# A change to a kernel

A Trainium2 kernel in raw Bass. Each change is traced through the code before it is run; then its result is given, and at the end why.

## The inputs

From the reference program:

~~~python
D_MODEL = 2048
BATCH = 1
SEQ = 256
DEPTH = 1
CHUNK = 64
EPS = 1e-6
M_HEADS = 8
M_HEAD_DIM = D_MODEL // M_HEADS
M_WIDTH = M_HEADS * M_HEAD_DIM
M_CONV = 4
A_HEADS = 8
A_QK_DIM = D_MODEL // (2 * A_HEADS * 2) * 2
A_V_DIM = 2 * A_QK_DIM
A_QK_WIDTH = A_HEADS * 2 * A_QK_DIM
A_WIDTH = A_HEADS * A_V_DIM
Q_BLOCK = 128
ALIBI_SLOPES = 2.0 ** (-8.0 * np.arange(1, A_HEADS + 1) / A_HEADS)
D_FF = 5632
FF_CONV = 3
IN_SIZES = (2 * M_WIDTH,
            M_WIDTH,
            M_WIDTH,
            2 * M_HEADS,
            A_QK_WIDTH,
            A_QK_WIDTH,
            A_WIDTH,
            2 * D_MODEL)
IN_TOTAL = int(sum(IN_SIZES))
IN_SPLITS = [int(s) for s in np.cumsum(IN_SIZES)[:-1]]
kernel_name = 'hybrid_mlstm_diffattn_convffn'
_drawn_inputs = setup_inputs
def setup_inputs(seed: int = 0) -> dict:
    key = jax.random.key(seed)
    ks = jax.random.split(key, 24)
    f32 = jnp.float32
    def nrm(k, shape, scale):
        return jax.random.normal(k, shape, f32) * scale
    def gain(k, n):
        return 1.0 + nrm(k, (DEPTH, n), 0.02)
    b_i = nrm(ks[3], (DEPTH, M_HEADS), 0.1)
    b_f = jnp.linspace(3.0, 6.0, M_HEADS, dtype=f32)[None, :] + nrm(ks[4], (DEPTH, M_HEADS), 0.1)
    return {
        'x': nrm(ks[0], (BATCH, SEQ, D_MODEL), 1.0),
        'g_pre_mix': gain(ks[1], D_MODEL),
        'w_in': nrm(ks[2], (DEPTH, D_MODEL, IN_TOTAL), D_MODEL ** -0.5),
        'b_gates': jnp.concatenate([b_i, b_f], axis=-1),
        'm_conv_w': nrm(ks[5], (DEPTH, M_CONV, 2 * M_WIDTH), M_CONV ** -0.5),
        'm_conv_b': nrm(ks[6], (DEPTH, 2 * M_WIDTH), 0.02),
        'm_head_norm': gain(ks[7], M_WIDTH),
        'lambda_q1': nrm(ks[8], (DEPTH, A_QK_DIM), 0.1),
        'lambda_k1': nrm(ks[9], (DEPTH, A_QK_DIM), 0.1),
        'lambda_q2': nrm(ks[10], (DEPTH, A_QK_DIM), 0.1),
        'lambda_k2': nrm(ks[11], (DEPTH, A_QK_DIM), 0.1),
        'a_head_norm': gain(ks[12], A_WIDTH),
        'w_branch_m': nrm(ks[13], (DEPTH, M_WIDTH, D_MODEL), M_WIDTH ** -0.5),
        'w_branch_a': nrm(ks[14], (DEPTH, A_WIDTH, D_MODEL), A_WIDTH ** -0.5),
        'w_out': nrm(ks[15], (DEPTH, D_MODEL, D_MODEL), D_MODEL ** -0.5),
        'g_post_mix': gain(ks[16], D_MODEL),
        'g_pre_ffn': gain(ks[17], D_MODEL),
        'w_up': nrm(ks[18], (DEPTH, D_MODEL, 2 * D_FF), D_MODEL ** -0.5),
        'ffn_conv_w': nrm(ks[19], (DEPTH, FF_CONV, 2 * D_FF), FF_CONV ** -0.5),
        'ffn_conv_b': nrm(ks[20], (DEPTH, 2 * D_FF), 0.02),
        'w_down': nrm(ks[21], (DEPTH, D_FF, D_MODEL), D_FF ** -0.5),
        'g_post_ffn': gain(ks[22], D_MODEL),
    }
def setup_inputs(seed=0):
    import zlib
    import numpy as np
    out = dict(_drawn_inputs(seed))
    spreads = {}
    factors = {'m_conv_b': 8.0,
     'm_head_norm': 6.09,
     'a_head_norm': 4.23,
     'g_post_mix': 3.504,
     'g_pre_ffn': 3.415,
     'ffn_conv_b': 3.428,
     'g_post_ffn': 4.887}
    for name, (base, spread) in spreads.items():
        noise = np.random.default_rng([zlib.crc32(name.encode()), seed]).standard_normal(out[name].shape)
        drawn = base * np.exp(spread * noise) if base else spread * noise
        out[name] = __import__('jax').numpy.asarray(drawn.astype(out[name].dtype))
    for name, factor in factors.items():
        out[name] = (out[name] * factor).astype(out[name].dtype)
    return out
~~~

## The kernel

This version passes the check below. Parts that the changes do not touch are left out, as marked.

~~~python
from contextlib import ExitStack
import numpy as np
import concourse.bass as bass
from concourse import mybir
F32 = mybir.dt.float32
F32R = mybir.dt.float32r
ALU = mybir.AluOpType
ACT = mybir.ActivationFunctionType
AX_X = mybir.AxisListType.X
ds = bass.ds
P = 128
T = 256
TB = T // P
D = 2048
KT = D // P
HEADS = 8
HD = D // HEADS
QKD = 128
DFF = 5632
FT = DFF // P
CHUNK = 64
V_PITCH = HD + 4
AT_TWO, AT_ONE, AT_LAST, AT_ALL = V_PITCH, P + 4, 2 * V_PITCH, 2 * V_PITCH + 2 * (P + 4)
EPS = 1e-6
LAM_INIT = 0.2
SCALE_A = float(QKD) ** -0.5
M_Q, M_K, M_V, M_O = 0, D, 2 * D, 3 * D
M_IF = 4 * D
A_Q = M_IF + 2 * HEADS
A_K, A_V, G_M, G_A = A_Q + D, A_Q + 2 * D, A_Q + 3 * D, A_Q + 4 * D
RING = 4
UNIT = 1024
PITCH = UNIT + 32
LOOKAHEAD = 3
UNITS_CHUNK = KT // 2
TURNS_MIX, U_MIX = 4, 8 * UNITS_CHUNK
TURNS_BR, U_BR = 4, 3 * UNITS_CHUNK
TURNS_OUT, U_OUT = KT // 4, 8
TURNS_UP, U_UP = DFF // 512, 2 * UNITS_CHUNK
TURNS_DOWN, U_DOWN = FT // 4, 8
BASE_MIX = 0
BASE_BR = BASE_MIX + TURNS_MIX * U_MIX
BASE_OUT = BASE_BR + TURNS_BR * U_BR
BASE_UP = BASE_OUT + TURNS_OUT * U_OUT
BASE_DOWN = BASE_UP + TURNS_UP * U_UP
UNITS = BASE_DOWN + TURNS_DOWN * U_DOWN
def away(u):
    return u % RING * PITCH
def level_h(u):
    return u % RING * PITCH + (-16 if u % 2 else 16)
def level_ks(u):
    return u % RING * PITCH + (0 if u % 2 else 32)
def home_mix(u):
    return level_h(u) if u % U_MIX // UNITS_CHUNK in (2, 5) else away(u)
C_ID, C_GPM, C_GMH, C_GAH, C_GPF = 0, 128, 144, 160, 176
C_GBI, C_GBF = 192, 193
C_MCW, C_MCB = 194, 322
C_FCW, C_FCB = 354, 618
C_ALL = 706
C_WITH_GATES = C_ALL + KT * 2 * HEADS
C_EARLY = 144
F_ROW, LO_ROW = 32, 64
X_MS, X_RS, S_MS, S_RS = 0, 6, 8, 13
HALF = D // 2
PIECES = ((0, 0, HALF), (0, HALF, HALF), (1, 0, HALF), (1, HALF, HALF // 2), (1, HALF + HALF // 2, HALF // 2))
PIECES_EARLY = (0, 1, 3)
ROW_PIECES = ((0, 0, HALF), (0, HALF, HALF)) + tuple((1, c, HALF // 2) for c in range(0, D, HALF // 2))
QUARTER = D // 4
PIECES_OF = [[i for i, p in enumerate(PIECES) if p[0] == b] for b in range(TB)]
ROW_PIECES_OF = [[i for i, p in enumerate(ROW_PIECES) if p[0] == b] for b in range(TB)]
X1_PIECES = ((0, 0, HALF), (0, HALF, HALF), (1, 0, T), (1, T, T)) + tuple((1, c, HALF // 2) for c in range(HALF // 2, D, HALF // 2))
X_PIECES = ((0, 2), (2, 4), (4, 8), (8, 12), (12, 16))
S_ALIBI, S_TRI, S_SLOPE, S_ALL = 0, 384, 512, 520
def shape_constants():
    c = np.zeros((P, S_ALL), np.float32)
    q = P + np.arange(P)[:, None]
    k = np.arange(T)[None, :]
    late = np.where(k // CHUNK <= q // CHUNK, -np.abs(q - k), -1e30)
    c[:, S_ALIBI:S_ALIBI + P] = late[:, P:]
    c[:, S_ALIBI + P:S_ALIBI + P + T] = late
    s, t = np.arange(P)[:, None], np.arange(P)[None, :]
    c[:, S_TRI:S_TRI + P] = np.where(s <= t, 0.0, -1e30)
    c[:, S_SLOPE:S_SLOPE + HEADS] = 2.0 ** (-8.0 * np.arange(1, HEADS + 1) / HEADS) / SCALE_A
    return c
def channel_rows(a):
    gate_bias = np.zeros((2, P), np.float32)
    gate_bias[0, 0:HEADS] = a["b_gates"][0, 0:HEADS]
    gate_bias[1, 0:HEADS] = a["b_gates"][0, HEADS:]
    rows = [np.eye(P, dtype=np.float32)]
    rows += [a[n].reshape(-1, P) for n in ("g_pre_mix", "m_head_norm", "a_head_norm", "g_pre_ffn")]
    rows += [gate_bias] + [a[n].reshape(-1, P) for n in ("m_conv_w", "m_conv_b", "ffn_conv_w", "ffn_conv_b")]
    gates = a["w_in"][0][:, M_IF:M_IF + 2 * HEADS].reshape(KT, P, 2 * HEADS).transpose(1, 0, 2).reshape(P, -1)
    by_channel = np.concatenate([np.concatenate(rows).T, gates], axis=1)
    tiles = a["x"][0].reshape(TB, P, KT, P).transpose(1, 2, 0, 3)
    x_pieces = [tiles[:, k0:k1] for k0, k1 in X_PIECES]
    return np.ascontiguousarray(np.concatenate([m.ravel() for m in (by_channel, *x_pieces)]).reshape(P, -1))
def build_layer(nc, x, w_in, w_branch_m, w_branch_a, w_out, g_post_mix, w_up, w_down, g_post_ffn,
# ... lines 98 to 109 left out
    rows_dram = nc.dram_tensor("rows_dram", [3, HEADS, T], F32, kind="Internal").ap()
    ctx = ExitStack()
    with ctx:
        def sb(name, shape, dt=F32, stack=ctx):
            return stack.enter_context(nc.sbuf_tensor(name, shape, dt))
        def sem(name):
            return ctx.enter_context(nc.semaphore(name))
# ... lines 117 to 120 left out
        h = sb("h", [P, 2 * KT * T + 16], F32R)
        h_hi, h_lo = (h[:, i * KT * T:(i + 1) * KT * T].rearrange("p (k t) -> p k t", t=T) for i in range(2))
        chan = sb("chan", [P, C_ALL])
        shp = sb("shp", [P, S_ALL])
        stat = sb("stat", [P, 16])
        terms = sb("terms", [P, 3, 4])
        rs_row = chan[:, C_FCW:C_FCW + T]
        ident = chan[:, C_ID:C_ID + P]
        mix = ExitStack()
        gm = sb("gm", [P, KT, T], stack=mix)
# ... lines 131 to 147 left out
        on = sb("on", [P, TB, 2, HD], stack=heads)
# ... lines 149 to 165 left out
        x1 = sb("x1", [P, TB, D])
        act = sb("act", [P, FT, T])
        gpost = sb("gpost", [P, 1, D])
        gap = sb("gap", [P, 5 * KT * T - TB * D - FT * T - D])
        up_row, up_reps = gap[:, 0:T], gap[:, T:2 * T]
        xn = sb("xn", [P, TB, D])
        gate = xn[:, 0, :].rearrange("p (t c) -> p t c", c=T)
        poly = xn[:, 1, :].rearrange("p (t c) -> p t c", c=T)
        ps = ctx.enter_context(nc.psum_tensor("ps", [P, 8, 512], F32))
        raw_loaded = [sem(f"raw_loaded{i}") for i in range(RING)]
        first_loaded = sem("first_loaded")
        raw_free = sem("raw_free")
        hi_done = sem("hi_done")
        lo_done = raw_free
        pe_done = sem("pe_done")
        x_loaded = [sem(f"x_loaded{i}") for i in range(len(X_PIECES))]
        zero_tile = sem("zero_tile")
        chan_loaded = sem("chan_loaded")
        tables_loaded = sem("tables_loaded")
        wif_loaded = sem("wif_loaded")
        lam_loaded = sem("lam_loaded")
        chan_ready = sem("chan_ready")
        x_ms = sem("x_ms")
        x_sum = sem("x_sum")
        x_rs = sem("x_rs")
        h_psum = sem("h_psum")
        h_hi_done = sem("h_hi_done")
        first_hi = sem("first_hi")
        first_lo = sem("first_lo")
        h_done = sem("h_done")
        wif_h = sem("wif_h")
        wif_ready = sem("wif_ready")
        gates_psum = sem("gates_psum")
        gates_lo = sem("gates_lo")
        gates_sb = sem("gates_sb")
        gates_log = sem("gates_log")
        wif_zero = sem("wif_zero")
        pool_step = sem("pool_step")
        gate_io2 = sem("gate_io2")
        gates_ready = sem("gates_ready")
        lam_dots = sem("lam_dots")
        lam_exp = sem("lam_exp")
        lam_ready = sem("lam_ready")
        rs_rep = sem("rs_rep")
        rs_psum = sem("rs_psum")
        rs_ready = sem("rs_ready")
        read_qk = sem("read_qk")
        read_v = sem("read_v")
        read_dve = sem("read_dve")
        read_og = sem("read_og")
        read_gm = sem("read_gm")
        og_ready = sem("og_ready")
        gm_ready = sem("gm_ready")
        conv_bias = sem("conv_bias")
        conv_sum = sem("conv_sum")
# ... lines 221 to 283 left out
        def tile_bank(k):
            return 2 if k == 0 else (3, 4, 5, 6, 7, 2, 3, 4)[k // 2]
        def early_bank(k):
            return 7 if k == 0 else (2, 3, 4, 5, 6, 7, 4, 5)[k // 2]
        def early_place(k):
            return ps[:, early_bank(k), k % 2 * T:k % 2 * T + T]
        rs_tiles = rs_row.unsqueeze(1).broadcast_to([P, 4, T])
# ... lines 291 to 294 left out
        def two_blocks(at):
            return at[:, 0:2 * AT_TWO].rearrange("p (j c) -> p j c", j=2)[:, :, 0:2 * P]
        def last_block(at):
            return at[:, AT_LAST:AT_ALL].rearrange("p (j c) -> p j c", j=2)[:, :, 0:P]
        def block(at, j, part):
            c = AT_LAST + j * AT_ONE if part == 2 else j * AT_TWO + part * P
            return at[:, c:c + P]
# ... lines 302 to 309 left out
        def ends_group(k):
            return k == 0 or k % 2 == 1
        def begins_group(k):
            return k == 1 or k % 2 == 0
        def groups_with(count, k):
            return count // KT * 9 + (k + 1 if k < 2 else k // 2 + 2)
        def piece(tensor, i):
            b, c0, n = PIECES[i]
            return tensor[:, b, c0:c0 + n]
        def row_piece(tensor, i, pieces=ROW_PIECES):
            b, c0, n = pieces[i]
            return tensor[:, b, c0:c0 + n]
        def ps_piece(i):
            b, c0, n = PIECES[i]
            return ps[:, 4 * b + c0 // 512:4 * b + (c0 + n) // 512, :].rearrange("p b c -> p (b c)")
        def rows_place(u, by_halves):
            return (u % 4, u // 4) if by_halves else (u // 2, u % 2)
        def last_split(u):
            if u < RING:
                return w_hi[:, level_ks(u):level_ks(u) + UNIT], w_lo[:, level_ks(u):level_ks(u) + UNIT]
            return h_units[0][:, u % RING, :], h_units[1][:, u % RING, :]
        def next_tile(u, first, last):
            if first:
                return {5: 4, 6: 5, 7: 6}.get(u)
            if last:
                return {0: 3}.get(u)
            return u // 2 + 3 if u % 2 == 0 else None
        def units_done(n):
            return n + 1 + RING
        @program.sync
        def _(sp):
            def load(n, slot, dst_src):
                sp.wait_ge(raw_free, n + 1)
                dst, src = dst_src
                sp.dma_start(dst, src).then_inc(raw_loaded[slot], 16)
            def chunk_unit(u, view, col):
                k = 2 * (u % UNITS_CHUNK)
                return raw[:, u % RING, :].rearrange("p (k c) -> p k c", k=2), view[:, k:k + 2, ds(col, 512)]
# ... lines 348 to 363 left out
            def load_x(i):
                k0, k1 = X_PIECES[i]
                sp.dma_start(gm[:, k0:k1, :], x_pieces[i]).then_inc(x_loaded[i], 16)
# ... lines 367 to 375 left out
            def mix_loads(turn, skip):
                for c, base in enumerate((A_Q, A_K, A_V, M_Q, M_K, M_V, M_O, G_M)):
                    for i in range(UNITS_CHUNK):
                        u = c * UNITS_CHUNK + i
                        if u >= skip:
                            load(turn * U_MIX + (u - U_MIX), u % RING, chunk_unit(u, w_in_v, turn * 512 + (base - 512)))
# ... lines 382 to 400 left out
        def _(pool):
            steps = [0]
            def then(ins):
                steps[0] += 1
                ins.then_inc(pool_step, 1)
                pool.wait_ge(pool_step, steps[0])
            def root(out_ap, in_ap, eps):
                n = out_ap.shape[1]
                nc.gpsimd.tensor_tensor(out_ap, in_ap, terms[:, eps, 0:n], ALU.add)
                pool.drain()
                return nc.gpsimd.tensor_tensor(out_ap, out_ap, terms[:, 0, 0:n], ALU.pow)
# ... lines 412 to 418 left out
            PADS = 128
# ... lines 420 to 423 left out
            def inverse_root(b, column, ready, count, out_column, done):
                pool.wait_ge(ready, count)
                nc.gpsimd.tensor_tensor(stat[:, out_column + b:out_column + b + 1], stat[:, column:column + 1],
                                        terms[:, 0, 0:1], ALU.pow).then_inc(done, 1)
# ... lines 428 to 446 left out
            then(nc.gpsimd.tensor_scalar(F, F, -40.0, None, ALU.max))
            then(nc.gpsimd.tensor_scalar(src[:, PADS:], src[:, PADS:], -1.0, None, ALU.mult))
            def root_a(g):
                pool.wait_ge(a_ss, g + 1)
                root(ss[:, 4:8], ss[:, 0:4], 1).then_inc(a_rs, 1)
            def root_m(g):
                pool.wait_ge(m_d2, g + 1)
                pool.wait_ge(m_ss, g + 1)
                den = den2[:].rearrange("p j b -> p (j b)")
                nc.gpsimd.tensor_tensor(den, den, terms[:, 1, :], ALU.mult)
                pool.drain()
                nc.gpsimd.tensor_tensor(ss[:, 8:12], ss[:, 8:12], den, ALU.add)
                pool.drain()
                root(ss[:, 12:16], ss[:, 8:12], 2).then_inc(m_rs, 1)
            root_a(0)
# ... lines 462 to 482 left out
        def _(scalar):
            def copy(out_ap, in_ap, scale=1.0):
                return nc.scalar.activation(out_ap, in_ap, ACT.Copy, scale=scale)
            def split(n4, n, slot, at):
                scalar.wait_ge(raw_loaded[slot], n4 * 16 + 16)
                scalar.wait_ge(pe_done, n + 1)
                copy(w_hi[:, at:at + UNIT], raw[:, slot, :]).then_inc(hi_done, 1)
            def split_ahead(turn, per_turn, base, u, home):
                u += LOOKAHEAD
                split(turn * (per_turn // RING) + (base + u) // RING, turn * per_turn + (base + u), u % RING, home(u))
            def banks(lo, n, k):
                return ps[:, lo:lo + n, :].rearrange("p b (t c) -> p (b t) c", c=k)
            def norm_tiles(count, gain, between):
                for k in range(KT):
                    if k in between:
                        between[k]()
                    if begins_group(k):
                        scalar.wait_ge(h_psum, groups_with(count, k))
                    ins = copy(h_hi[:, k, :], ps[:, tile_bank(k), k % 2 * T:k % 2 * T + T],
                               scale=chan[:, gain + k:gain + k + 1])
                    if ends_group(k):
                        ins.then_inc(h_hi_done, 1)
            def split_first(c, done):
                if c:
                    scalar.wait_ge(raw_loaded[0], 16)
                at = away(0) + c
                copy(w_hi[:, at:at + 512], raw[:, 0, c:c + 512]).then_inc(done, 1)
            def squares(src, i, place, scratch, column, done):
                b, c0, n = place
                nc.scalar.activation(scratch[:, b * D + c0:b * D + c0 + n], src, ACT.Square, scale=float(D) ** -0.5,
                                     accum_out=stat[:, column + i:column + i + 1]).then_inc(done, 1)
            scalar.dma_start(chan[:, 0:C_EARLY], by_channel[:, 0:C_EARLY]).then_inc(chan_loaded, 16)
            def early_tile(k):
                if begins_group(k):
                    scalar.wait_ge(h_psum, groups_with(0, k))
                ins = copy(h_hi[:, k, :], early_place(k), scale=chan[:, C_GPM + k:C_GPM + k + 1])
                if ends_group(k):
                    ins.then_inc(h_hi_done, 1)
            def row_squares(b, half):
                for i in range(len(X_PIECES)):
                    if X_PIECES[i][0] < (half + 1) * KT // 2 and X_PIECES[i][1] > half * KT // 2:
                        scalar.wait_ge(x_loaded[i], 16)
                k0 = half * KT // 2
                nc.scalar.activation(ha_hi[:, k0:k0 + KT // 2, b * P:(b + 1) * P], gm[:, k0:k0 + KT // 2, b * P:(b + 1) * P],
                                     ACT.Square, scale=float(D) ** -0.5,
                                     accum_out=stat[:, X_MS + 2 * b + half:X_MS + 2 * b + half + 1]).then_inc(x_ms, 1)
            def wif_high():
                scalar.wait_ge(wif_loaded, 16)
                scalar.wait_ge(wif_zero, 1)
                copy(hm_hi[:, :, 0:HEADS], wif_raw[:, :, 0:HEADS])
                copy(hm_hi[:, :, F_ROW:F_ROW + HEADS], wif_raw[:, :, HEADS:]).then_inc(wif_h, 1)
            scalar.wait_ge(zero_tile, 1)
            copy(kT[:, 2, 0:P], zeros)
            scalar.wait_ge(chan_loaded, 16)
            early_tile(0)
            scalar.wait_ge(first_loaded, 16)
            scalar.wait_ge(pe_done, 1)
            split_first(0, first_hi)
            early_tile(1)
            split_first(512, hi_done)
            early_tile(2)
            early_tile(3)
            for u in range(1, RING):
                split(0, u, u, away(u))
                if u == 1:
                    row_squares(0, 0)
                if u < 3:
                    early_tile(2 * u + 2)
                    early_tile(2 * u + 3)
            row_squares(1, 0)
            scalar.dma_start(chan[:, C_EARLY:C_FCW], by_channel[:, C_EARLY:C_FCW]).then_inc(chan_loaded, 16)
            scalar.dma_start(shp[:], consts).then_inc(tables_loaded, 16)
            lams = on[:].rearrange("p a b c -> p (a b c)")
            scalar.dma_start(lams[:, 0:4 * QKD], lambdas.partition_broadcast(P)).then_inc(lam_loaded, 16)
            def gate_rows():
                scalar.wait_ge(gates_psum, 1)
                for part, row in ((iT, LO_ROW), (f_lo, LO_ROW + F_ROW)):
                    ins = copy(part, ps[row:row + HEADS, 7, 0:T])
                ins.then_inc(gates_lo, 1)
            def scale_rows():
                scalar.wait_ge(rs_psum, 1)
                copy(rs_row, ps[:, 6, 0:T]).then_inc(rs_ready, 1)
            early_steps = {3: lambda: row_squares(0, 1), 5: lambda: row_squares(1, 1), 6: wif_high, 9: scale_rows,
                           10: gate_rows}
            def gate_exponents():
                scalar.wait_ge(gates_sb, 1)
                nc.scalar.activation(gate_log, fT, ACT.Abs)
                scalar.drain()
                nc.scalar.activation(gate_log, gate_log, ACT.Exp, scale=-1.0)
                scalar.wait_ge(lam_dots, 1)
                nc.scalar.activation(lam[:, 0:2], lam[:, 0:2], ACT.Exp).then_inc(lam_exp, 1)
                scalar.drain()
                nc.scalar.activation(gate_log, gate_log, ACT.Ln, bias=1.0).then_inc(gates_log, 1)
                scalar.wait_ge(chan_loaded, 32)
                scalar.wait_ge(chan_ready, 1)
            scaled = prob[:].rearrange("p a b -> p (a b)")[:, 0:4 * T].rearrange("p (t c) -> p t c", c=T)
            def conv_terms(g, c, dst, tiles):
                for t in tiles:
                    tile = g * 4 + (t + (KT if c == 4 else 0))
                    ins = nc.scalar.activation(dst[:, t, :], scaled[:, t, :], ACT.Identity, bias=chan[:, ds(tile + C_MCB, 1)],
                                               scale=chan[:, ds(tile + (C_MCW + 96), 1)])
                ins.then_inc(conv_bias, 1)
            def mix_turn(g, first):
                for u in range(U_MIX):
                    if first and 1 <= u < 5:
                        early_tile(2 * u + 6)
                        early_tile(2 * u + 7)
                    if u or not first:
                        split_ahead(g, U_MIX, BASE_MIX, u, home_mix)
# ... lines 592 to 621 left out
                    if u == 37:
                        scalar.wait_ge(a_onT, g + 1)
                        for t in range(4):
                            ins = nc.scalar.activation(ha_hi[:, ds(g * 4 + t, 1), :],
                                                       ps[:, 4 + t // 2:5 + t // 2, t % 2 * T:t % 2 * T + T], ACT.Copy,
                                                       scale=chan[:, ds(g * 4 + (C_GAH + t), 1)])
                        ins.then_inc(a_hi, 1)
                    if u in (31, 32, 39, 40):
# ... lines 630 to 677 left out
            def first_tiles(src, scale, ready):
                scalar.wait_ge(*ready)
                for k in range(RING):
                    copy(ks_hi[:, k:k + 1, :], src[:, k:k + 1, :], scale=scale).then_inc(ks_h, 1)
            def branch_turn(g, last):
                for u in range(U_BR):
                    split_ahead(g, U_BR, BASE_BR, u, away)
                    if u == 7:
                        scalar.wait_ge(ga_read, g + 2)
                        nc.scalar.activation(ga[:], ga[:], ACT.Tanh, scale=0.5).then_inc(ga_ready, 1)
                    if last and u == 11:
                        first_tiles(y, 0.5, (y_ready, 2))
# ... lines 690 to 692 left out
            def split_last(first_unit, u):
                n = first_unit + u
                scalar.wait_ge(raw_loaded[u % RING], n // RING * 16 + 16)
                if u < RING:
                    scalar.wait_ge(pe_done, n + 1)
                copy(last_split(u)[0], raw[:, u % RING, :]).then_inc(hi_done, 1)
            def rows_phase(turns, per_turn, base, src, scale, src_ready, then_load, rest=None):
                if rest:
                    rest()
                def turn(g, first, last):
                    for u in range(per_turn):
                        if not last:
                            split_ahead(g, per_turn, base, u, level_ks)
                        elif u + LOOKAHEAD < per_turn:
                            split_last(g * per_turn + base, u + LOOKAHEAD)
                        if first and u == 5:
                            scalar.wait_ge(*src_ready)
                            then_load()
                        k = next_tile(u, first, last)
                        if k:
                            copy(ks_hi[:, k % RING:k % RING + 1, :], src[:, ds(g * 4 + k, 1), :], scale=scale).then_inc(ks_h, 1)
# ... lines 714 to 717 left out
            def load_residual():
                scalar.dma_start(x1[:], x_v).then_inc(xres_loaded, 16)
                scalar.dma_start(chan[:, C_FCW:C_ALL], by_channel[:, C_FCW:C_ALL]).then_inc(up_loaded, 16)
                scalar.dma_start(gpost[:, 0, :], g_post_mix[0].partition_broadcast(P)).then_inc(gpost_loaded, 16)
            rows_phase(TURNS_OUT, U_OUT, BASE_OUT, y, 0.5, (y_ready, TURNS_BR + 1), load_residual)
            act_flat = act[:].rearrange("p t c -> p (t c)")
            def output_squares(i, phase):
                if i in PIECES_EARLY:
                    scalar.wait_ge(piece_done, phase * len(PIECES_EARLY) + PIECES_EARLY.index(i) + 1)
                else:
                    last = (BASE_UP, UNITS)[phase] - 1
                    scalar.wait_ge(pe_done, units_done(last if i == len(PIECES) - 1 else last - RING))
                squares(ps_piece(i), i, PIECES[i], act_flat, S_MS, ms_piece)
            def residual_squares(i):
                scalar.wait_ge(x1_ready, i + (1 if i < 2 else 2))
                squares(row_piece(x1, i), i, ROW_PIECES[i], act_flat[:, TB * D:], X_MS, x_ms)
            def first_up_split(u):
                scalar.wait_ge(raw_loaded[u], BASE_UP // RING * 16 + 16)
                copy(w_hi[:, away(u):away(u) + UNIT], raw[:, u, :]).then_inc(hi_done, 1)
# ... lines 737 to 748 left out
            scalar.wait_ge(up_loaded, 16)
            def up_terms(g, first_tile, dst):
                for t in range(4):
                    tile = g * 4 + (first_tile + t)
                    ins = nc.scalar.activation(dst[:, t, :], raw_up[:, t, :], ACT.Identity,
                                               bias=chan[:, ds(tile + C_FCB, 1)], scale=chan[:, ds(tile + (C_FCW + 176), 1)])
                    if t % 2:
                        ins.then_inc(up_bias, 1)
            def value_terms(g):
                scalar.wait_ge(val_copied, g + 1)
                up_terms(g, FT, gate[:, 4:8, :])
# ... lines 760 to 785 left out
            def load_gain():
                scalar.dma_start(gpost[:, 0, :], g_post_ffn[0].partition_broadcast(P)).then_inc(gpost_loaded, 16)
# ... lines 788 to 792 left out
        def _(vec):
            def stt(out_ap, in0, scalar, in1, op0, op1):
                return nc.vector.scalar_tensor_tensor(out=out_ap, in0=in0, scalar=scalar, in1=in1, op0=op0, op1=op1)
            def split(n, slot, at):
                vec.wait_ge(hi_done, n + 1)
                nc.vector.tensor_tensor(w_lo[:, at:at + UNIT], raw[:, slot, :],
                                        w_hi[:, at:at + UNIT].bitcast(F32), ALU.subtract).then_inc(lo_done, 1)
            def split_ahead(turn, per_turn, base, u, home):
                u += LOOKAHEAD
                split(turn * per_turn + (base + u), u % RING, home(u))
            def norm_tiles(count, gain, between):
                for k in range(KT):
                    if k in between:
                        between[k]()
                    if begins_group(k):
                        vec.wait_ge(h_hi_done, groups_with(count, k))
                    stt(h_lo[:, k, :], ps[:, tile_bank(k), k % 2 * T:k % 2 * T + T], chan[:, gain + k:gain + k + 1],
                        h_hi[:, k, :].bitcast(F32), ALU.mult, ALU.subtract).then_inc(h_done, 1)
            nc.vector.sem_inc(raw_free, RING)
            nc.vector.memset(zeros, 0.0).then_inc(zero_tile, 1)
            for starts_at_one in (m_gated, y_ready, ga_read, bm_read, ba_read, act_ready):
                nc.vector.sem_inc(starts_at_one, 1)
            def partial_sum(pieces, column, ready, before, j):
                first = stat[:, column + pieces[0]:column + pieces[0] + 1]
                vec.wait_ge(ready, before + pieces[j] + 1)
                nc.vector.tensor_scalar(first, first, stat[:, column + pieces[j]:column + pieces[j] + 1], None, ALU.add)
                vec.drain()
            def full_sum(pieces, column, ready, before, done):
                first = stat[:, column + pieces[0]:column + pieces[0] + 1]
                i = pieces[-1]
                vec.wait_ge(ready, before + i + 1)
                nc.vector.tensor_scalar(first, first, stat[:, column + i:column + i + 1], EPS, ALU.add, ALU.add).then_inc(done, 1)
            def mean_square(pieces, column, ready, before, done):
                for j in range(1, len(pieces) - 1):
                    partial_sum(pieces, column, ready, before, j)
                full_sum(pieces, column, ready, before, done)
            vec.wait_ge(chan_loaded, 16)
            def split_first(c, hi, lo):
                at = away(0) + c
                vec.wait_ge(hi, 1)
                nc.vector.tensor_tensor(w_lo[:, at:at + 512], raw[:, 0, c:c + 512], w_hi[:, at:at + 512].bitcast(F32),
                                        ALU.subtract).then_inc(lo, 1)
            def early_tile(k):
                if begins_group(k):
                    vec.wait_ge(h_hi_done, groups_with(0, k))
                stt(h_lo[:, k, :], early_place(k), chan[:, C_GPM + k:C_GPM + k + 1], h_hi[:, k, :].bitcast(F32),
                    ALU.mult, ALU.subtract).then_inc(h_done, 1)
            def wif_parts():
                vec.wait_ge(wif_h, 1)
                for col, c0 in ((0, 0), (F_ROW, HEADS)):
                    ins = nc.vector.tensor_tensor(hm_hi[:, :, LO_ROW + col:LO_ROW + col + HEADS], wif_raw[:, :, c0:c0 + HEADS],
                                                  hm_hi[:, :, col:col + HEADS].bitcast(F32), ALU.subtract)
                ins.then_inc(wif_ready, 1)
            early_tile(0)
            split_first(0, first_hi, first_lo)
            early_tile(1)
            split_first(512, hi_done, lo_done)
            early_tile(2)
            early_tile(3)
            for u in range(1, RING):
                split(u, u, away(u))
                if u < 3:
                    early_tile(2 * u + 2)
                    early_tile(2 * u + 3)
            def row_sums():
                for b in range(TB):
                    vec.wait_ge(x_ms, 3 + b)
                    first = stat[:, X_MS + 2 * b:X_MS + 2 * b + 1]
                    nc.vector.tensor_scalar(first, first, stat[:, X_MS + 2 * b + 1:X_MS + 2 * b + 2], EPS,
                                            ALU.add, ALU.add).then_inc(x_sum, 1)
            def repeat_scales():
                for b in range(TB):
                    vec.wait_ge(x_rs, b + 1)
                    ins = nc.vector.tensor_scalar(rs_reps[:, b * P:(b + 1) * P], ident, 0.0, stat[:, X_RS + b:X_RS + b + 1],
                                                  ALU.mult, ALU.add)
                ins.then_inc(rs_rep, 1)
            def gate_sums():
                vec.wait_ge(gates_lo, 1)
                nc.vector.tensor_tensor(iT, ps[0:HEADS, 7, 0:T], iT, ALU.add)
                nc.vector.tensor_tensor(fT, ps[F_ROW:F_ROW + HEADS, 7, 0:T], f_lo, ALU.add)
                vec.drain()
                nc.vector.tensor_tensor(iT, iT, rs_row[0:HEADS, :], ALU.mult)
                nc.vector.tensor_tensor(fT, fT, rs_row[0:HEADS, :], ALU.mult)
                vec.drain()
                vec.wait_ge(chan_loaded, 32)
                nc.vector.tensor_scalar(iT, iT, chan[0:HEADS, C_GBI:C_GBI + 1], None, ALU.add)
                nc.vector.tensor_scalar(fT, fT, chan[0:HEADS, C_GBF:C_GBF + 1], None, ALU.add).then_inc(gates_sb, 1)
            lams = on[:].rearrange("p a b c -> p (a b c)")
            def lambda_dots():
                vec.wait_ge(chan_loaded, 32)
                nc.vector.tensor_scalar(chan[:, C_GMH:C_GMH + KT], chan[:, C_GMH:C_GMH + KT], 0.5, None, ALU.mult)
                nc.vector.tensor_scalar(chan[:, C_GAH:C_GAH + KT], chan[:, C_GAH:C_GAH + KT], 1.0 - LAM_INIT, None,
                                        ALU.mult).then_inc(chan_ready, 1)
                vec.wait_ge(lam_loaded, 16)
                nc.vector.tensor_tensor(lams[:, 512:768], lams[:, 0:256], lams[:, 256:512], ALU.mult)
                vec.drain()
                nc.vector.reduce_sum(lam[:, 0:2], lams[:, 512:768].rearrange("p (a c) -> p a c", a=2), AX_X).then_inc(lam_dots, 1)
            def lambda_full():
                vec.wait_ge(lam_exp, 1)
                stt(lam[:, 2:3], lam[:, 1:2], -LAM_INIT, lam[:, 0:1], ALU.add, ALU.subtract)
                vec.wait_ge(chan_loaded, 32)
                vec.wait_ge(tables_loaded, 16)
            alibi = shp[:, S_ALIBI:S_ALIBI + 384].unsqueeze(1).broadcast_to([P, 2, 384])
# ... lines 896 to 898 left out
            def tiles_of(pair):
                return ps[:, 2 * pair:2 * pair + 2, :].rearrange("p b (t c) -> p (b t) c", c=T)
            def by_token(out_ap, pair, done_unit, read):
                vec.wait_ge(pe_done, done_unit)
                nc.vector.tensor_tensor(out_ap, tiles_of(pair), rs_tiles, ALU.mult).then_inc(read, 1)
            def conv_taps(g, src, dst, tiles, taps, first_tile, weight, stride):
                for j in range(1, taps):
                    for t in tiles:
                        tile = g * 4 + (first_tile + t)
                        ins = stt(dst[:, t, j:], src[:, t, 0:T - j],
                                  chan[:, ds(tile + (weight + (taps - 1 - j) * stride), 1)], dst[:, t, j:], ALU.mult, ALU.add)
                    if j < taps - 1:
                        vec.drain()
                return ins
            def mix_turn(g, first):
                for u in range(U_MIX):
                    if first and 1 <= u < 5:
                        early_tile(2 * u + 6)
                        early_tile(2 * u + 7)
                    if u or not first:
                        split_ahead(g, U_MIX, BASE_MIX, u, home_mix)
# ... lines 920 to 927 left out
                    if u in (18, 20):
                        j = (u - 18) // 2
                        vec.wait_ge(a_score, g * 2 + (j + 1))
                        stt(prob[:, 2 * j:2 * j + 2, :], alibi, shp[:, ds(g * 2 + (S_SLOPE + j), 1)],
                            ps[:, 4 + 2 * j:6 + 2 * j, 0:384], ALU.mult, ALU.add)
                        vec.drain()
                        nc.vector.reduce_max(mx[:, j, 0, :], prob[:, 2 * j:2 * j + 2, 0:128], AX_X)
                        nc.vector.reduce_max(mx[:, j, 1, :], prob[:, 2 * j:2 * j + 2, 128:384], AX_X)
                        vec.drain()
                        nc.vector.tensor_scalar(mx[:, j, :, :], mx[:, j, :, :], -SCALE_A, None, ALU.mult).then_inc(a_max, 1)
                    if u in (21, 23):
                        j = (u - 21) // 2
# ... lines 940 to 1034 left out
            def rows_known():
                vec.wait_ge(rs_ready, 1)
# ... lines 1037 to 1040 left out
            def halves(ap):
                return ap.rearrange("p (a t) c -> p a (t c)", a=2)
            def branch_sum(g):
                vec.wait_ge(pe_done, g * U_BR + units_done(BASE_BR + U_BR - 1))
                vec.wait_ge(ga_ready, g + 1)
                stt(halves(y_tmp[:]), halves(ga[:]), 1.0, ps[:, 2:4, :], ALU.add, ALU.mult).then_inc(ba_read, 1)
                vec.drain()
                nc.vector.tensor_tensor(y[:, ds(g * 4, 4), :], y[:, ds(g * 4, 4), :], y_tmp[:], ALU.add).then_inc(y_ready, 1)
            def tile_rest(src, scale, k, slot, count):
                vec.wait_ge(ks_h, count)
                stt(ks_lo[:, slot:slot + 1, :], src[:, k, :], scale, ks_hi[:, slot:slot + 1, :].bitcast(F32),
                    ALU.mult, ALU.subtract).then_inc(ks_done, 1)
            def first_tiles(src, scale, tiles_before):
                for k in range(RING):
                    tile_rest(src, scale, slice(k, k + 1), k, tiles_before + k + 1)
# ... lines 1056 to 1072 left out
            def split_last(first_unit, u):
                vec.wait_ge(hi_done, first_unit + u + 1)
                hi, lo = last_split(u)
                nc.vector.tensor_tensor(lo, raw[:, u % RING, :], hi.bitcast(F32), ALU.subtract).then_inc(lo_done, 1)
            def rows_phase(turns, per_turn, base, src, scale, tiles_before, rest, late_rest={}):
                rest()
                def turn(g, first, last):
                    for u in range(per_turn):
                        if not last:
                            split_ahead(g, per_turn, base, u, level_ks)
                        elif u + LOOKAHEAD < per_turn:
                            split_last(g * per_turn + base, u + LOOKAHEAD)
                        if first and u in late_rest:
                            late_rest[u]()
                        k = next_tile(u, first, last)
                        if k:
                            tile_rest(src, scale, ds(g * 4 + k, 1), k % RING, g * 4 + (tiles_before + k + 1))
# ... lines 1090 to 1094 left out
            def gain_piece(i, phase):
                b, c0, n = PIECES[i]
                vec.wait_ge(ms_piece, phase * len(PIECES) + i + 1)
                nc.vector.tensor_tensor(piece(xn, i), ps_piece(i), gpost[:, 0, c0:c0 + n], ALU.mult).then_inc(gained, 1)
            def residual(b, phase, dst, done, pieces):
                vec.drain()
                vec.wait_ge(mix_rs, TB * phase + b + 1)
                for i in range(len(pieces)):
                    if pieces[i][0] == b:
                        stt(row_piece(dst, i, pieces), row_piece(xn, i, pieces), stat[:, S_RS + b:S_RS + b + 1],
                            row_piece(x1, i, pieces), ALU.mult, ALU.add).then_inc(done, 1)
# ... lines 1106 to 1123 left out
            def value_copy(g):
                vec.wait_ge(pe_done, g * U_UP + units_done(BASE_UP + U_UP - 1))
                nc.vector.tensor_tensor(raw_up, tiles_of(1), up_tiles, ALU.mult).then_inc(val_copied, 1)
            def value_head(g):
                vec.wait_ge(up_bias, g * 4 + 3)
                conv_taps(g, raw_up, gate[:, 4:8, :], (0, 1), 3, FT, C_FCW, 88)
            def value_tail(g):
                vec.wait_ge(up_bias, g * 4 + 4)
                conv_taps(g, raw_up, gate[:, 4:8, :], (2, 3), 3, FT, C_FCW, 88)
                vec.drain()
                stt(act[:, ds(g * 4, 4), :], gate[:, 0:4, :], 0.5, gate[:, 4:8, :], ALU.mult, ALU.mult).then_inc(act_ready, 1)
# ... lines 1135 to 1183 left out
        def _(pe):
            def three(out_ap, stat_hi, stat_lo, mov_hi, mov_lo, start, stop):
                nc.tensor.matmul(out_ap, stat_hi, mov_hi, start=start, stop=False, skip_group_check=True)
                nc.tensor.matmul(out_ap, stat_hi, mov_lo, start=False, stop=False, skip_group_check=True)
                return nc.tensor.matmul(out_ap, stat_lo, mov_hi, start=False, stop=stop, skip_group_check=True)
            def ready(n):
                pe.wait_ge(lo_done, n + 1 + RING)
            def unit_channels(u, pair, a_hi_t, a_lo_t, rows=range(2)):
                for kk in rows:
                    k = 2 * (u % UNITS_CHUNK) + kk
                    for t in range(4):
                        c = away(u) + kk * 512 + t * P
                        last = three(ps[:, 2 * pair + t // 2, t % 2 * T:t % 2 * T + T],
                                     w_hi[:, c:c + P], w_lo[:, c:c + P], a_hi_t[:, k, :], a_lo_t[:, k, :],
                                     start=k == 0 and t % 2 == 0, stop=k == KT - 1)
                if 1 in rows:
                    last.then_inc(pe_done, 1)
            def unit_tokens(u, pair):
                for kk in range(2):
                    k = 2 * (u % UNITS_CHUNK) + kk
                    c = level_h(u) + kk * 512
                    for b in range(TB):
                        last = three(ps[:, 2 * pair + b, :], h_hi[:, k, b * P:(b + 1) * P], h_lo[:, k, b * P:(b + 1) * P],
                                     w_hi[:, c:c + 512], w_lo[:, c:c + 512],
                                     start=k == 0, stop=k == KT - 1)
                last.then_inc(pe_done, 1)
            def tile(k, b):
                ins = nc.tensor.transpose(ps[:, tile_bank(k), k % 2 * T + b * P:k % 2 * T + (b + 1) * P],
                                          x1[:, b, k * P:(k + 1) * P], ident)
                if b and ends_group(k):
                    ins.then_inc(h_psum, 1)
            def again(times, tiles):
                for i in range(times):
                    k = i % tiles
                    nc.tensor.transpose(ps[:, tile_bank(k), k % 2 * T:k % 2 * T + P], x1[:, 0, k * P:(k + 1) * P], ident)
            def head_values(j, place):
                for b, parts in ((0, ((0, 0),)), (1, ((1, 0), (2, 1)))):
                    for i, (part, s) in enumerate(parts):
                        out_ap = place(b)
                        n = out_ap.shape[1]
                        last = three(out_ap, block(at_hi, j, part), block(at_lo, j, part),
                                     v_hi[:, s, j, 0:n], v_lo[:, s, j, 0:n], start=i == 0, stop=i == len(parts) - 1)
                return last
            def heads_out():
                for t in range(4):
                    for b in range(TB):
                        last = nc.tensor.transpose(ps[:, 4 + t // 2, t % 2 * T + b * P:t % 2 * T + (b + 1) * P],
                                                   on[:, b, t // 2, t % 2 * P:(t % 2 + 1) * P], ident)
                return last
            nc.tensor.sem_inc(pe_done, RING)
            def warm(n):
                for i in range(n):
                    nc.tensor.matmul(ps[:, 0, 0:P], zeros, zeros, start=True, stop=True)
            pe.wait_ge(zero_tile, 1)
            warm(6)
            def early_tiles(pair):
                for i in range(len(X_PIECES)):
                    if X_PIECES[i][0] == 2 * pair:
                        pe.wait_ge(x_loaded[i], 16)
                for k in (2 * pair, 2 * pair + 1):
                    for b in range(TB):
                        ins = nc.tensor.transpose(early_place(k)[:, b * P:(b + 1) * P], gm[:, k, b * P:(b + 1) * P], ident)
                    if ends_group(k):
                        ins.then_inc(h_psum, 1)
            def first_products():
                a_hi, a_lo = h_hi[:, 0, :], h_lo[:, 0, :]
                def place(t):
                    return ps[:, t // 2, t % 2 * T:t % 2 * T + T], slice(away(0) + t * P, away(0) + (t + 1) * P)
                pe.wait_ge(first_hi, 1)
                pe.wait_ge(h_hi_done, 1)
                for t in range(4):
                    out_ap, c = place(t)
                    nc.tensor.matmul(out_ap, w_hi[:, c], a_hi, start=t % 2 == 0, stop=False, skip_group_check=True)
                early_tiles(1)
                pe.wait_ge(h_done, 1)
                for t in range(4):
                    out_ap, c = place(t)
                    nc.tensor.matmul(out_ap, w_hi[:, c], a_lo, start=False, stop=False, skip_group_check=True)
                pe.wait_ge(first_lo, 1)
                for t in range(4):
                    out_ap, c = place(t)
                    nc.tensor.matmul(out_ap, w_lo[:, c], a_hi, start=False, stop=False, skip_group_check=True)
            def gates():
                pe.wait_ge(wif_ready, 1)
                for k in range(KT):
                    nc.tensor.matmul(ps[:, 7, 0:T], hm_hi[:, k, 0:P], h_hi[:, k, :], start=k == 0, stop=False,
                                     skip_group_check=True)
                    last = nc.tensor.matmul(ps[:, 7, 0:T], hm_hi[:, k, 0:P], h_lo[:, k, :], start=False, stop=k == KT - 1,
                                            skip_group_check=True)
                last.then_inc(gates_psum, 1)
            def scales_by_token():
                pe.wait_ge(rs_rep, 1)
                for b in range(TB):
                    last = nc.tensor.matmul(ps[:, 6, b * P:(b + 1) * P], rs_reps[:, b * P:(b + 1) * P], ident, start=True, stop=True)
                last.then_inc(rs_psum, 1)
            def grouped_unit(u):
                def place(kk, t):
                    c = away(u) + kk * 512 + t * P
                    return ps[:, t // 2, t % 2 * T:t % 2 * T + T], 2 * u + kk, slice(c, c + P)
                pe.wait_ge(hi_done, u + 1)
                for kk in range(2):
                    pe.wait_ge(h_done, 2 * u + kk + 1)
                    for t in range(4):
                        out_ap, k, c = place(kk, t)
                        nc.tensor.matmul(out_ap, w_hi[:, c], h_hi[:, k, :], start=False, stop=False, skip_group_check=True)
                        nc.tensor.matmul(out_ap, w_hi[:, c], h_lo[:, k, :], start=False, stop=False, skip_group_check=True)
                ready(u)
                for kk in range(2):
                    for t in range(4):
                        out_ap, k, c = place(kk, t)
                        last = nc.tensor.matmul(out_ap, w_lo[:, c], h_hi[:, k, :], start=False, stop=False, skip_group_check=True)
                last.then_inc(pe_done, 1)
            pe.wait_ge(chan_loaded, 16)
            early_tiles(0)
            warm(2)
            for g in range(TURNS_MIX):
                for u in range(U_MIX):
# ... lines 1301 to 1310 left out
                    if g == 0 and u < UNITS_CHUNK:
# ... lines 1312 to 1315 left out
                        for kk in {0: range(1, 2), 1: (), 2: ()}.get(u, range(2)):
                            ready(u)
                            pe.wait_ge(h_done, 2 * u + kk + 1)
                            unit_channels(u, 0, h_hi, h_lo, range(kk, kk + 1))
                        for pair in ((2, 3), (4,), (5,), (6,), (7,))[u] if u < 5 else ():
                            early_tiles(pair)
# ... lines 1322 to 1328 left out
                    else:
                        unit_channels(u, c % 2, h_hi, h_lo)
                    if u == 17:
                        pe.wait_ge(read_qk, g * 2 + 2)
# ... lines 1333 to 1407 left out
                def waits(g, u, first, last=False):
                    k, half = rows_place(u, first or last)
                    if first and k == 0:
                        bank_waits(half)
                    if half == 0:
                        pe.wait_ge(ks_done, g * 4 + (tiles_before + k + 1))
                    ready(g * per_turn + (base + u))
                def turn(g, first):
                    for u in range(per_turn):
                        waits(g, u, first)
                        for b in range(TB):
                            ins = rows_unit(u, b, first, False)
                        ins.then_inc(pe_done, 1)
# ... lines 1421 to 1433 left out
            def out_banks(half):
                if half == 0:
                    pe.wait_ge(ga_read, TURNS_BR + 1)
                    pe.wait_ge(bm_read, TURNS_BR + 1)
                    pe.wait_ge(m_on, TURNS_MIX)
                else:
                    pe.wait_ge(ba_read, TURNS_BR + 1)
# ... lines 1441 to 1462 left out
            def first_up_unit(u):
                def place(kk, t):
                    c = away(u) + kk * 512 + t * P
                    return ps[:, t // 2, t % 2 * T:t % 2 * T + T], 2 * u + kk, slice(c, c + P)
                def products(kk, weights, tiles, start=False):
                    for t in range(4):
                        out_ap, k, c = place(kk, t)
                        last = nc.tensor.matmul(out_ap, weights[:, c], tiles[:, k, :], start=start and t % 2 == 0, stop=False,
                                                skip_group_check=True)
                    return last
                if u == 0:
                    ready(BASE_UP)
                    pe.wait_ge(h_hi_done, 10)
                    products(0, w_hi, h_hi, True)
                    products(0, w_lo, h_hi)
# ... lines 1478 to 1484 left out
                    products(1, w_hi, h_lo)
                    products(1, w_lo, h_hi).then_inc(pe_done, 1)
                    return
                pe.wait_ge(hi_done, BASE_UP + u + 1)
# ... lines 1489 to 1493 left out
                products(0, w_lo, h_hi)
                products(1, w_lo, h_hi).then_inc(pe_done, 1)
            def late_tiles(u):
                if u == 2:
# ... lines 1498 to 1531 left out
            def down_banks(half):
                pe.wait_ge(*((gate_copied, TURNS_UP) if half == 0 else (val_copied, TURNS_UP)))
            rows_phase(TURNS_DOWN, U_DOWN, BASE_DOWN, KT, down_banks)
_INS = ['x', 'w_in', 'w_branch_m', 'w_branch_a', 'w_out', 'g_post_mix', 'w_up', 'w_down', 'g_post_ffn']
def kernel(**inputs):
# ... lines 1537 to 1545 left out
    for name, a in laid.items():
        arrays[f"in_{name}"] = a
        args.append(nc.dram_tensor(f"in_{name}", a.shape, mybir.dt.from_np(a.dtype), kind="ExternalInput").ap())
    args.append(nc.dram_tensor("out", (1, T, D), F32, kind="ExternalOutput").ap())
# ... lines 1550 to 1553 left out
~~~

## The check

Each version is built for the chip and then run in the instruction-level simulator with its race detector on. The run must end, and the outputs must be finite and agree with the reference within bounds. A version can fail by a data race, a semaphore race, a deadlock, NaN or inf, wrong values, a read of memory that it has not written, or a refusal by the build. The simulator fills memory that was never written with NaN and refuses most reads of bytes that still belong to an earlier tile.

## Change 1, to the kernel above

~~~diff
--- before.py
+++ after.py
@@ -190,6 +190,7 @@
         x_rs = sem("x_rs")
         h_psum = sem("h_psum")
         h_hi_done = sem("h_hi_done")
+        first_tile = sem("first_tile")
         first_hi = sem("first_hi")
         first_lo = sem("first_lo")
         h_done = sem("h_done")
@@ -533,11 +534,11 @@
                 copy(hm_hi[:, :, F_ROW:F_ROW + HEADS], wif_raw[:, :, HEADS:]).then_inc(wif_h, 1)
             scalar.wait_ge(zero_tile, 1)
             copy(kT[:, 2, 0:P], zeros)
-            scalar.wait_ge(chan_loaded, 16)
-            early_tile(0)
+            nc.scalar.sem_inc(h_hi_done, 1)
             scalar.wait_ge(first_loaded, 16)
             scalar.wait_ge(pe_done, 1)
             split_first(0, first_hi)
+            scalar.wait_ge(chan_loaded, 16)
             early_tile(1)
             split_first(512, hi_done)
             early_tile(2)
@@ -843,6 +844,9 @@
                     ins = nc.vector.tensor_tensor(hm_hi[:, :, LO_ROW + col:LO_ROW + col + HEADS], wif_raw[:, :, c0:c0 + HEADS],
                                                   hm_hi[:, :, col:col + HEADS].bitcast(F32), ALU.subtract)
                 ins.then_inc(wif_ready, 1)
+            vec.wait_ge(h_psum, 1)
+            nc.vector.tensor_scalar(h_hi[:, 0, :], early_place(0), chan[:, C_GPM:C_GPM + 1], None, ALU.mult).then_inc(first_tile, 1)
+            vec.drain()
             early_tile(0)
             split_first(0, first_hi, first_lo)
             early_tile(1)
@@ -1250,7 +1254,7 @@
                 def place(t):
                     return ps[:, t // 2, t % 2 * T:t % 2 * T + T], slice(away(0) + t * P, away(0) + (t + 1) * P)
                 pe.wait_ge(first_hi, 1)
-                pe.wait_ge(h_hi_done, 1)
+                pe.wait_ge(first_tile, 1)
                 for t in range(4):
                     out_ap, c = place(t)
                     nc.tensor.matmul(out_ap, w_hi[:, c], a_hi, start=t % 2 == 0, stop=False, skip_group_check=True)
~~~

### Trace

1. Hunks in order.
 - A new semaphore `first_tile`.
 - ScalarE: `early_tile(0)` goes and `nc.scalar.sem_inc(h_hi_done, 1)` takes its place. `scalar.wait_ge(chan_loaded, 16)` moves below `split_first(0, first_hi)`.
 - VectorE: new `wait_ge(h_psum, 1)`, a `tensor_scalar` from PSUM bank 7 into `h_hi[:, 0, :]` raising `first_tile`, and a drain.
 - TensorE: `first_products` waits for `first_tile` 1 instead of `h_hi_done` 1.

2. The name. `first_tile` is also a parameter of `conv_taps` and `up_terms`, and those shadow it locally with integers. The VectorE insertion and `first_products` read the outer semaphore in the printed lines. The semaphore allocations on lines 221 to 283 are left out, so the total cannot be formed; growth is one.

3. Does `h_hi_done` keep its count? `groups_with(0, 0)` is 1, `groups_with(0, 1)` is 2, `groups_with(0, 2)` is 3 and `groups_with(0, 14)` is 9. Increments used to come from k = 0, 1, 3, 5, ..., 15, nine in all. Now `sem_inc` gives 1 and k = 1, 3, ..., 15 give eight, so nine again. The later `pe.wait_ge(h_hi_done, 10)` equals `groups_with(16, 0)` and keeps its meaning.

4. Can a wait at 2 be met without tile 1? Only the early `sem_inc` and ScalarE's `early_tile(1)` can bring the value to 2, and the second is attached to the copy of tile 1. Both come from ScalarE's own stream, and the sequencer increment precedes the copy. `h_hi_done` may reach 1 before tile 0 exists, so the wait at 1 in VectorE's `early_tile(0)` now protects nothing; data order for tile 0 must come from elsewhere.

5. What orders VectorE's read of tile 0? The writer is the new `tensor_scalar` and the reader is `stt(h_lo[:, 0, :], ..., h_hi[:, 0, :].bitcast(F32), ...)`, on the same engine. The Trainium skill's VectorE page warns that the automatic flush does not make such a read safe without a semaphore or something between. Here an explicit `vec.drain()` stands between them, and the PSUM page says a drain waits for the engine to go fully idle. That orders it.

6. Source of the new write. `early_place(0)` is bank 7, columns 0 to 255. TensorE's `early_tiles(0)` performs both transposes for k = 0, and `ends_group(0)` puts the `h_psum` increment on the last. VectorE's wait at 1 is met by exactly that; k = 1 raises it to 2 afterwards. The gain is `chan[:, 128:129]`, inside the first 144 columns, and `vec.wait_ge(chan_loaded, 16)` stands earlier in VectorE's stream.

7. Legality: one PSUM fp32 tensor input, one `[P, 1]` SBUF scalar and an SBUF F32R output. VectorE already writes F32R in `h_lo` through `stt`. The product is the one ScalarE formed with `scale=`; if the two engines round it differently, `h_lo` is taken from the stored `h_hi`, so the sum compensates.

8. TensorE's read. `first_products` reads `a_hi = h_hi[:, 0, :]` after `wait_ge(first_tile, 1)`, and that increment sits on the write. Later readers, such as `gates()`, are on TensorE after this wait. ScalarE no longer knows that tile 0 was written; its later `norm_tiles` overwrite waits for `h_psum` from transposes that TensorE issues long after `first_products`, which carries the order.

9. Bank conflicts. Bank 7 is next written for k = 10 and 11 by `early_tiles(5)`. By then TensorE has passed `pe.wait_ge(h_done, 1)`, raised by `early_tile(0)`'s `stt`, which follows the new read. ScalarE starts at k = 1 in bank 2 after `h_psum` 2. `warm(2)` writes bank 0, and k = 2, 3 go to bank 3. No meeting of engines.

10. The moved wait. `split_first(0, first_hi)` reads `raw` and writes `w_hi` only, with `first_loaded` and `pe_done` in front. `early_tile(1)` is the first to use `chan` and follows the moved wait.

11. Is there a cycle? TensorE's `early_tiles(0)` needs only `zero_tile`, `chan_loaded` and `x_loaded[0]`. VectorE then raises `first_tile`; ScalarE's `split_first` needs `first_loaded` and `pe_done` 1, which `sem_inc(pe_done, RING)` supplies. `first_products` follows both. Its `h_done` wait needs VectorE's `early_tile(0)`, which needs the sequencer increment only. No loop appears.

12. The aliases on lines 117 to 120 and 131 to 147 and part of `mix_turn` are left out, but tile 0's address is unchanged. The riskiest new access is `h_hi[:, 0, :]` on VectorE, written then read; `vec.drain()` closes it locally and `first_tile` closes it for TensorE. The forecast is a pass.

Verdict before the run: it passes the check (chance of passing: 88 in 100).

### Result

The version passed the check. It also gave the right result on a Trainium2 chip.

## Why change 1 passed

A near version failed with a semaphore race:

~~~text
SemaphoreRace: DVE (I-3474) waits for semaphore $123 h_hi_done >= 1, which can be met by DVE (I-3472) (incremented it to 1) and also by Activation (I-1421) (incremented it to 2): on hardware the wait may pass after either.
~~~

From that version to this one:

~~~diff
--- before.py
+++ after.py
@@ -191,4 +191,5 @@
         h_psum = sem("h_psum")
         h_hi_done = sem("h_hi_done")
+        first_tile = sem("first_tile")
         first_hi = sem("first_hi")
         first_lo = sem("first_lo")
@@ -534,4 +535,5 @@
             scalar.wait_ge(zero_tile, 1)
             copy(kT[:, 2, 0:P], zeros)
+            nc.scalar.sem_inc(h_hi_done, 1)
             scalar.wait_ge(first_loaded, 16)
             scalar.wait_ge(pe_done, 1)
@@ -844,5 +846,6 @@
                 ins.then_inc(wif_ready, 1)
             vec.wait_ge(h_psum, 1)
-            nc.vector.tensor_scalar(h_hi[:, 0, :], early_place(0), chan[:, C_GPM:C_GPM + 1], None, ALU.mult).then_inc(h_hi_done, 1)
+            nc.vector.tensor_scalar(h_hi[:, 0, :], early_place(0), chan[:, C_GPM:C_GPM + 1], None, ALU.mult).then_inc(first_tile, 1)
+            vec.drain()
             early_tile(0)
             split_first(0, first_hi, first_lo)
@@ -1252,5 +1255,5 @@
                     return ps[:, t // 2, t % 2 * T:t % 2 * T + T], slice(away(0) + t * P, away(0) + (t + 1) * P)
                 pe.wait_ge(first_hi, 1)
-                pe.wait_ge(h_hi_done, 1)
+                pe.wait_ge(first_tile, 1)
                 for t in range(4):
                     out_ap, c = place(t)
~~~

Tile 0 moves to VectorE, while ScalarE still counts the other groups on `h_hi_done`. The weak place is that counter. In the near version, VectorE's `tensor_scalar` raised `h_hi_done` and ScalarE's tile 1 copy raised it too. The message names the pair: the wait at 1 "can be met by DVE (I-3472)" and "also by Activation (I-1421)". A value of 1 could therefore mean tile 1 rather than tile 0. That rule is the message's.

Here `nc.scalar.sem_inc(h_hi_done, 1)` keeps every early increment on ScalarE, in stream order. One comes from `sem_inc` and eight from k = 1, 3, ..., 15, so the total stays nine and `groups_with` still fits.

The wait at 1 in VectorE's `early_tile(0)` no longer says anything about tile 0. The data is covered elsewhere: `vec.drain()` stands between the write of `h_hi[:, 0, :]` and its read by `stt`, and TensorE waits for `first_tile`, raised by the write itself. The skill's VectorE page says the automatic flush does not make such a same-engine read safe, and the PSUM page says an explicit drain waits for idle. VectorE's source in bank 7 is covered by `vec.wait_ge(h_psum, 1)`.

The trace in hindsight. The forecast was right. Steps 3 and 4 decided it: nine increments, all from ScalarE. Steps 5 and 8 then supplied the order that the wait at 1 no longer gives, through the drain and `first_tile`. Step 4 did not say that two engines raising one counter, with the increment the wait does not count ordered neither after the wait nor after the increment it counts, is the fault to avoid, although its single-engine finding excludes it. The open doubts in steps 2 and 12, the semaphore total and the aliases on left-out lines, are settled by the pass for this version. The separate chip run gave the right result. Step 7's possible rounding difference did no measurable harm there, and its size was not measured.

To carry over. When one group of a counted semaphore moves to another engine, check that every increment a wait does not count is ordered after that wait or after the increments it counts, as in one ordered stream, and that each wait emptied of meaning has its data ordered by another semaphore or an explicit drain.
